# A change to a kernel

A Trainium2 kernel in raw Bass. Each change is traced through the code before it is run; then its result is given, and at the end why.

## The inputs

From the reference program:

~~~python
D_MODEL = 1024
BATCH = 1
SEQ = 1024
DEPTH = 1
D_MIX = D_MODEL
POOL_WIDTH = D_MIX // 4
POOL_WINDOWS = (2, 4, 8, 16)
N_POOL_GROUPS = len(POOL_WINDOWS)
POOL_GROUP_DIM = POOL_WIDTH // N_POOL_GROUPS
SSD_WIDTH = D_MIX - POOL_WIDTH
SSD_HEAD_DIM = 64
SSD_HEADS = SSD_WIDTH // SSD_HEAD_DIM
SSD_GROUPS = 4
SSD_HEADS_PER_GROUP = SSD_HEADS // SSD_GROUPS
SSD_STATE = 128
SSD_CONV = 4
SSD_CHUNK = 128
SSD_CONV_DIM = SSD_WIDTH + 2 * SSD_GROUPS * SSD_STATE
IN_PROJ_DIM = POOL_WIDTH + SSD_WIDTH + SSD_CONV_DIM + SSD_HEADS
N_EXPERT_GROUPS = 4
EXPERTS_PER_GROUP = 8
N_EXPERTS = N_EXPERT_GROUPS * EXPERTS_PER_GROUP
TOP_K = 2
EXPERT_FF = 512
MOE_BLOCK = 128
NORM_EPS = 1e-6
N_MIXERS = 4
HEAD_DIM = 64
N_Q_HEADS = D_MODEL // HEAD_DIM
N_KV_HEADS = 4
GQA_GROUP = N_Q_HEADS // N_KV_HEADS
ATTN_Q_DIM = N_Q_HEADS * HEAD_DIM
ATTN_KV_DIM = N_KV_HEADS * HEAD_DIM
ATTN_IN_DIM = ATTN_Q_DIM + 2 * ATTN_KV_DIM
SWA_WINDOW = 128
SWA_BLOCK = 128
MOBA_BLOCK = 256
def setup_inputs(seed=0):
    out = dict(first_inputs(seed))
    for name, value in second_inputs(seed + 1).items():
        if name != "x":
            out[name + "_2"] = value
    return out
def setup_inputs(seed=0):
    import zlib
    import numpy as np
    out = dict(_drawn_inputs(seed))
    spreads = {}
    factors = {'b_group': 6.06,
     'b_router': 4.984,
     'norm_mix_2': 5.799,
     'norm_ffn_2': 4.076,
     'swa_sinks_2': 31.464}
    for name, (base, spread) in spreads.items():
        noise = np.random.default_rng([zlib.crc32(name.encode()), seed]).standard_normal(out[name].shape)
        drawn = base * np.exp(spread * noise) if base else spread * noise
        out[name] = __import__('jax').numpy.asarray(drawn.astype(out[name].dtype))
    for name, factor in factors.items():
        out[name] = (out[name] * factor).astype(out[name].dtype)
    return out
~~~

## The kernel

This version passes the check below. Parts that the changes do not touch are left out, as marked.

~~~python
from contextlib import ExitStack, contextmanager
import concourse.bass as bass
from concourse import mybir
import numpy as np
ALU = mybir.AluOpType
ACT = mybir.ActivationFunctionType
AX = mybir.AxisListType
F32 = mybir.dt.float32
F32R = mybir.dt.float32r
I32 = mybir.dt.int32
P = 128
T = 1024
D = 1024
KT = D // P
NT = T // P
HALF = 512
POOL_T, SSD_T, CONV_T = 2, 6, 14
CONV = 4
HEADS, HD, GROUPS, STATE = 12, 64, 4, 128
# ... lines 20 to 22 left out
EG, EPG = 4, 8
NE = EG * EPG
FF = 512
TOK = 32
CT = P // TOK
NGRP = -(-(2 * T // TOK + NE - 1) // CT)
# ... lines 29 to 35 left out
EPS = 1e-6
# ... lines 37 to 49 left out
CONSTS = {}
# ... lines 51 to 56 left out
class Lane:
    def __init__(self, stage, key):
        self.stage, self.key = stage, key
        self.sem = stage.sem("n_" + key)
        self.count, self.i, self.per, self.base, self.loops = CREDIT, None, 0, 0, 0
    def start(self, eng):
        self.e = eng
        eng.sem_inc(self.sem, CREDIT)
        return eng
    def at(self):
        return self.count if self.i is None else self.i * self.per + self.count
    def __call__(self, ins, name=None):
        ins.then_inc(self.sem, 1)
# ... lines 70 to 73 left out
    def settle(self):
        self.e.wait_ge(self.sem, self.at())
# ... lines 76 to 86 left out
        self.stage.marks[key] = self.count - start
        self.count = start + trips * self.per
        self.per = 0
class Stage:
# ... lines 91 to 101 left out
    def sb(self, name, shape, dt=F32):
        return self.ctx.enter_context(self.nc.sbuf_tensor(f"{self.name}_{name}", shape, dt))
    def ps(self, name, shape, dt=F32):
        return self.ctx.enter_context(self.nc.psum_tensor(f"{self.name}_{name}", shape, dt))
    def sem(self, name):
        self.sems.append(self.ctx.enter_context(self.nc.semaphore(f"{self.name}_{name}")))
        return self.sems[-1]
    def block(self):
        return self.nc.Block()
    def wait(self, eng, lane, name, i=None):
        count, per, trips = self.counts.get((self.name, lane.key, name), (CREDIT + 1, 0, 0))
        if trips and i is None:
            i = trips - 1
        eng.wait_ge(lane.sem, count + per * i if trips and per else count)
class Steps:
    def __init__(self, st, lead, owner):
        self.lead, self.owner = lead, owner
        self.sem = {n: st.sem("s_" + n) for names in owner.values() for n in names}
    def start(self, e, eng):
        for n in self.owner[eng]:
            e.sem_inc(self.sem[n], self.lead)
    def done(self, ins, name):
        ins.then_inc(self.sem[name], 1)
    def skip(self, e, name):
        e.sem_inc(self.sem[name], 1)
    def wait(self, e, name, step):
        e.wait_ge(self.sem[name], step + (self.lead + 1))
class Gemm:
    def __init__(self, st, kt=KT, psum=True):
        self.st = st
        self.raw = st.sb("w_raw", [P, 2, kt * P])
        self.hi = st.sb("w_hi", [P, 2, kt * P], F32R)
        self.lo = st.sb("w_lo", [P, 2, kt * P], F32R)
        if psum:
            self.banks()
        self.s_loaded = [st.sem(f"w_loaded{b}") for b in range(2)]
        self.s_first, self.s_hi, self.s_split, self.s_mult, self.s_emptied = (
            st.sem(n) for n in ("w_first_hi", "w_hi", "w_split", "w_mult", "w_emptied"))
    def banks(self):
        self.acc = [self.st.ps(f"acc{b}", [P, T]) for b in range(2)]
    def load(self, sp, i, base, b, src, kt=KT):
        sp.wait_ge(self.s_split, 2 * i + (base + b + 1))
        sp.dma_start(self.raw[:, b, 0:kt * P], src).then_inc(self.s_loaded[b], 16)
    def split(self, pool, i, base, b, kt=KT):
        raw, hi, lo = (x[:, b, 0:kt * P] for x in (self.raw, self.hi, self.lo))
        pool.wait_ge(self.s_loaded[b], 16 * i + 16 * (base // 2 + 1))
        pool.wait_ge(self.s_mult, 2 * i + (base + b + 1))
        pool.nop(nofuse=True)
        pool.tensor_copy(hi, raw).then_inc(self.s_hi, 1)
        pool.wait_ge(self.s_hi, 2 * i + (base + b + 1))
        pool.tensor_tensor(lo, raw, hi.bitcast(F32), ALU.subtract).then_inc(self.s_split, 1)
    def first(self, sp=None, by=None, srcs=()):
        for b in range(2):
            if sp:
                sp.dma_start(self.raw[:, b, :], srcs[b]).then_inc(self.s_loaded[b], 16)
            if by:
                if b == 0:
                    by.sem_inc(self.s_split, 2)
                by.wait_ge(self.s_loaded[b], 16)
                by.nop(nofuse=True)
                by.tensor_copy(self.hi[:, b, :], self.raw[:, b, :]).then_inc(self.s_first, 1)
                by.wait_ge(self.s_first, b + 1)
                by.tensor_tensor(self.lo[:, b, :], self.raw[:, b, :], self.hi[:, b, :].bitcast(F32), ALU.subtract).then_inc(self.s_split, 1)
    def after_first(self, pool):
        pool.wait_ge(self.s_split, 4)
        pool.sem_inc(self.s_hi, 2)
    def mult(self, pe, i, base, b, xh, xl, kt=KT, hs=(0, HALF), before=None, to=None):
        pe.wait_ge(self.s_split, 2 * i + (base + b + 3))
        pe.wait_ge(self.s_emptied, 2 * i + (base + b + 1))
        for h in hs:
            o = self.acc[b][:, h:h + HALF] if to is None else self.acc[b][:, to:to + HALF]
            for k in range(kt):
                if before and h == hs[0]:
                    before(k)
                for t, (w, x) in enumerate(((self.hi, xh), (self.hi, xl), (self.lo, xh))):
                    m = pe.matmul(o, w[:, b, k * P:(k + 1) * P], x[:, k, h:h + HALF],
                                  start=(k == 0 and t == 0), stop=(k == kt - 1 and t == 2))
        m.then_inc(self.s_mult, 1)
    def ready(self, eng, i, base, b):
        eng.wait_ge(self.s_mult, 2 * i + (base + b + 3))
    def empty(self, ins):
        return ins.then_inc(self.s_emptied, 1)
    def emptied(self, eng, i, base, b):
        eng.wait_ge(self.s_emptied, 2 * i + (base + b + 3))
def tile_of(x, i, b=0, step=2):
    return x[:, bass.ds(step * i + b, 1), :].rearrange("p a t -> p (a t)")
class Kernel:
    def __init__(self, nc, ins, out, counts, marks):
        self.nc, self.ins, self.out, self.counts, self.marks = nc, ins, out, counts, marks
    def clear_sems(self, e):
        for s in self.done_sems:
            e.sem_clear(s)
    def stage(self, name):
        return Stage(self.nc, name, self.counts, self.marks)
    def build(self, upto=None):
        nc = self.nc
        with ExitStack() as ctx:
# ... lines 199 to 201 left out
            self.mod = sb("mod", [P, 48])
            self.x = sb("x_res", [P, KT, T])
            self.acc_sq = sb("acc_sq", [P, T])
            self.tables(sb)
            self.xt_dram = nc.dram_tensor("xt_scratch", (P, KT, T), F32).ap()
            self.h_dram = nc.dram_tensor("h_scratch", (T, D), F32).ap()
            self.y_dram = nc.dram_tensor("y_scratch", (NGRP * P, D), F32).ap()
            with nc.sbuf_tensor("xh_mix", [P, KT, T], F32R) as self.xh, nc.sbuf_tensor("xl_mix", [P, KT, T], F32R) as self.xl:
# ... lines 210 to 216 stand in the diff
                self.raw = self.weights.sb("raw", [P, RING, 2 * D])
                self.xg, self.idx = self.weights.sb("xg", [P, D]), self.weights.sb("idx", [P, 1], I32)
                self.s_w = [self.weights.sem(f"w{p}") for p in range(UT // 2)]
                self.s_idx, self.s_g = self.weights.sem("idx"), self.weights.sem("gathered")
                self.route()
                self.experts()
            self.xh = sb("xh", [P, KT, T], F32R)
            self.xl = sb("xl", [P, KT, T], F32R)
# ... lines 225 to 227 left out
    def col(self, name, k=0, n=1):
        a = COLS[name].start + k
        return self.cols[:, a:a + n]
    def const(self, name, rows=P):
        at = CONSTS[name]
        if at.start >= NEARLY:
            return self.late[0:rows, at.start - NEARLY:at.stop - NEARLY]
        return self.consts[0:rows, at]
    def rstd(self, st, sq_sum, total, rstd, name="rstd", after=None):
        def pe(e):
            after(e)
            for h in range(0, T, HALF):
                m = e.matmul(total[:, h:h + HALF], self.const("ones"), sq_sum[:, h:h + HALF], start=True, stop=True)
            st.pe(m, name + "_sum")
        def dve(e):
            st.wait(e, st.pe, name + "_sum")
            st.dve(e.tensor_scalar(rstd[:, :], total[:, :], 1.0 / D, EPS, ALU.mult, ALU.add))
            st.dve.settle()
            st.dve(e.reciprocal(rstd[:, :], rstd[:, :]), name + "_inv")
        def act(e):
            st.wait(e, st.dve, name + "_inv")
            st.act(e.activation(rstd[:, :], rstd[:, :], ACT.Sqrt), name)
        return pe, dve, act
    def scale_split(self, st, rstd, scale, shift, tmp, rstd_name):
        lanes = {0: st.dve, 1: st.dve if shift is not None else st.pool}
        def lo(e, k):
            st.wait(e, st.act, f"hi{k}")
            hi, out, t = self.xh[:, k, :].bitcast(F32), self.xl[:, k, :], tmp[:, k % 4, :]
            if shift is None:
                ins = e.tensor_tensor(out, t, hi, ALU.subtract)
            else:
                ins = e.scalar_tensor_tensor(out, t, shift[:, k:k + 1], hi, ALU.add, ALU.subtract)
            lanes[k % 2](ins, f"lo{k}")
        def dve(e):
            for k in range(KT + 1):
                if k < KT:
                    if k >= 4:
                        st.wait(e, lanes[k % 2], f"lo{k - 4}")
                    elif k == 0:
                        st.wait(e, st.act, rstd_name)
                    st.dve(e.scalar_tensor_tensor(tmp[:, k % 4, :], self.x[:, k, :], scale[:, k:k + 1], rstd[:, :],
                                                  ALU.mult, ALU.mult), f"scaled{k}")
                if k >= 1 and lanes[(k - 1) % 2] is st.dve:
                    lo(e, k - 1)
        def act(e):
            if shift is not None:
                st.wait(e, st.dve, "mod")
            for k in range(KT):
                st.wait(e, st.dve, f"scaled{k}")
                if shift is None:
                    st.act(e.activation(self.xh[:, k, :], tmp[:, k % 4, :], ACT.Copy), f"hi{k}")
                else:
                    st.act(e.activation(self.xh[:, k, :], tmp[:, k % 4, :], ACT.Identity, bias=shift[:, k:k + 1]), f"hi{k}")
        def pool(e):
            for k in range(1, KT, 2) if shift is None else ():
                lo(e, k)
        return dve, act, pool
    def sum_squares(self, st, sq, acc, ready, each=lambda e, k: None):
        def act(e):
            ready(e)
            for k in range(KT):
                if k >= 2:
                    st.wait(e, st.dve, f"sq_added{k - 2}")
                each(e, k)
                st.act(e.activation(sq[:, k % 2, :], self.x[:, k, :], ACT.Square), f"sq{k}")
        def dve(e, ks=range(KT)):
            for k in ks:
                st.wait(e, st.act, f"sq{k}")
                if k == 0:
                    st.dve(e.tensor_copy(acc[:, :], sq[:, 0, :]), "sq_added0")
                else:
                    st.dve.settle()
                    st.dve(e.tensor_tensor(acc[:, :], acc[:, :], sq[:, k % 2, :], ALU.add), f"sq_added{k}")
        return act, dve
    def modulation(self, st, wa, silu_c, s_wa, first, trips, per=3):
        s_ada = st.sem("ada")
# ... lines 304 to 307 left out
        def dve(e, i):
            for k in range(per):
                e.wait_ge(s_wa[k], 16 * i + 16)
                e.scalar_tensor_tensor(wa[k], wa[k], 1.0, silu_c[:, :], ALU.mult, ALU.mult,
                                       accum_out=self.mod[:, bass.ds(per * i + (first + k), 1)]).then_inc(s_ada, 1)
# ... lines 313 to 319 left out
            st.dve(e.tensor_scalar(self.mod[:, one], self.mod[:, one], 1.0, None, ALU.add), "mod")
        return load, dve, finish, s_ada
    def prepare(self):
        ins = self.ins
        with self.stage("prep") as st:
            xtok = st.sb("xtok", [P, 4, D])
            wa, silu_c = st.sb("wa", [P, 6, D]), st.sb("silu_c", [P, D])
            sq, acc, rstd, tmp = st.sb("sq", [P, 2, D]), st.sb("acc", [P, T]), st.sb("rstd", [P, T]), st.sb("tmp", [P, 4, T])
            turned = [st.ps(f"turned{b}", [P, D]) for b in range(2)]
            total = st.ps("total", [P, T])
            s_cols, s_c, s_out = st.sem("cols"), st.sem("c"), st.sem("xt_out")
            s_x, s_wa = [st.sem(f"x{b}") for b in range(4)], [st.sem(f"wa{b}") for b in range(6)]
            rstd_pe, rstd_dve, rstd_act = self.rstd(st, acc, total, rstd, after=lambda e: st.wait(e, st.dve, "sum3"))
            sc_dve, sc_act, sc_pool = self.scale_split(st, rstd, self.mod[:, 8:16], self.mod[:, 0:8], tmp, "rstd")
            ada_load, ada_dve, ada_finish, s_ada = self.modulation(st, [wa[:, k, :] for k in range(6)], silu_c, s_wa, 0, MOD_FIRST // 2, per=6)
            with st.block() as blk:
                @blk.sync
                def _(e):
                    e.dma_start(self.cols[:, :], ins["cols"]).then_inc(s_cols, 16)
                    e.dma_start(self.consts[:, :], ins["consts"][:, 0:NEARLY]).then_inc(s_cols, 16)
                    with e.Fori(0, NT // 4) as i:
                        for b in range(4):
                            st.wait(e, st.pe, f"turn{b}", i - 1)
                            e.dma_start(xtok[:, b, :], ins["x"][4 * i + b]).then_inc(s_x[b], 16)
# ... lines 344 to 350 left out
                def _(e):
                    st.pe.start(e)
                    e.wait_ge(s_cols, 32)
                    with st.pe.loop(NT // 4) as i:
                        for b in range(4):
                            e.wait_ge(s_x[b], 16 * i + 16)
                            st.wait(e, st.act, f"xt{(b - 2) % 4}", i if b >= 2 else i - 1)
                            for k in range(KT):
                                m = e.transpose(turned[b % 2][:, k * P:(k + 1) * P], xtok[:, b, k * P:(k + 1) * P], self.const("ident"))
                            st.pe(m, f"turn{b}")
                    rstd_pe(e)
# ... lines 362 to 378 left out
                def _(e):
# ... lines 380 to 382 left out
                    with st.dve.loop(NT // 4) as i:
                        for b in range(4):
                            st.wait(e, st.act, f"sq{b}", i)
# ... lines 386 to 395 left out
                def _(e):
                    st.pool.start(e)
                    sc_pool(e)
            self.done_sems = st.sems
    def mixer_in(self):
        ins, nc = self.ins, self.nc
        self.keep = ExitStack()
        sb = lambda n, s: self.keep.enter_context(nc.sbuf_tensor(n, s, F32))
        self.xbc = sb("xbc", [P, CONV_T, T])
        self.zs = self.x[:, 0:SSD_T, :]
# ... lines 406 to 409 left out
        with self.stage("in") as st:
# ... lines 411 to 429 left out
            with st.block() as blk:
                @blk.sync
                def _(e):
                    g.first(sp=e, srcs=[W[b] for b in range(2)])
                    e.dma_start(c_rows, ins["c_rows"]).then_inc(s_c, 16)
                    self.clear_sems(e)
                    with e.Fori(0, N_SILU + N_Z - 1) as i:
                        for b in range(2):
                            g.load(e, i, 2, b, W[2 * i + (2 + b)])
                        ada_load(e, i)
                    ada_load(e, N_SILU + N_Z - 1)
                    e.dma_start(wpool[:, :, :], ins["w_pool"]).then_inc(s_wp, 16)
                    for j, (b, base) in enumerate(TAIL):
                        g.load(e, 0, base, b, W[BD + j])
                @blk.gpsimd
                def _(e):
                    st.pool.start(e)
                    g.after_first(e)
                    with e.Fori(0, N_SILU + N_Z - 1) as i:
                        for b in range(2):
                            g.split(e, i, 2, b)
                    for b, base in TAIL:
                        g.split(e, 0, base, b)
# ... lines 453 to 487 left out
                def _(e):
# ... lines 489 to 528 left out
                    for j in range(POOL_T):
                        for h in range(2):
                            st.wait(e, st.pe, f"pool{j}{h}")
                            st.act(e.activation(self.xh[:, j, h * HALF:(h + 1) * HALF], mix[h][:, :], ACT.Copy,
                                                scale=self.col("pool_scale", j)), f"pool_hi{j}{h}")
                @blk.vector
                def _(e):
# ... lines 536 to 583 left out
                    for j in range(POOL_T):
# ... lines 585 to 597 left out
                        for half, src in ((0, s), (1, r)):
                            rows = slice(64 * half, 64 * half + 64)
                            first = self.consts[rows, CONSTS["pool_first"].start + 16 * j:CONSTS["pool_first"].start + 16 * j + 16]
                            inv = self.consts[rows, CONSTS["pool_inv"].start + j:CONSTS["pool_inv"].start + j + 1]
# ... lines 602 to 612 left out
    def ssd(self):
        ins, xbc = self.ins, self.xbc
        with self.stage("ssd") as st:
# ... lines 616 to 630 left out
            s_sel, s_fill, s_zeros, s_state0 = (st.sem(n) for n in ("sel", "fill", "zeros", "state0"))
# ... lines 632 to 639 left out
            steps = Steps(st, 4, {"pe": ("x_turned", "b_turned", "cb", "bc", "y", "states"),
# ... lines 641 to 643 left out
            done, wait = steps.done, steps.wait
# ... lines 645 to 650 left out
            with st.block() as blk:
                @blk.sync
                def _(e):
                    e.dma_start(sel[:, :], ins["sel"]).then_inc(s_sel, 16)
                    self.clear_sems(e)
                    e.wait_ge(s_zeros, 1)
                    with e.Fori(2 * T // P, NGRP) as i:
                        e.dma_start(self.y_dram[bass.ds(i * P, P), :].rearrange("p (a d) -> p a d", a=2), zeros.unsqueeze(1).to_broadcast([P, 2, HALF])).then_inc(s_fill, 16)
                    e.wait_ge(s_fill, 16 * (NGRP - 2 * T // P))
# ... lines 660 to 771 left out
                def _(e):
# ... lines 773 to 787 left out
                    def decay_cb(c, b):
                        wait(e, "exp_seg", c)
                        wait(e, "cbm", c)
                        done(e.tensor_tensor(groups(m[b], CH), groups(m[b], CH),
                                             heads(cbm, CH).unsqueeze(2).to_broadcast([P, GROUPS, HPG, CH]), ALU.mult), "m")
# ... lines 793 to 807 left out
                        if more:
                            x_dt(c + 1)
                    e.memset(state[:, :], 0.0).then_inc(s_state0, 1)
                    e.memset(zeros, 0.0).then_inc(s_zeros, 1)
                    e.wait_ge(s_state0, 1)
                    x_dt(0)
                    arguments(0, 0)
# ... lines 815 to 906 stand in the diff
                            g.split(e, i, 2, b)
                @blk.tensor
# ... lines 909 to 923 stand in the diff
                        else:
                            route(k - 1)
                    st.pe(route(KT - 1), "logits")
# ... lines 927 to 933 stand in the diff
                            st.wait(e, st.dve, f"added{k - 2}")
                        st.act(e.activation(sq[:, k % 2, :], x[:, k, :], ACT.Square), f"sq{k}")
                        e.dma_start(self.xt_dram[:, k, :], x[:, k, :]).then_inc(self.s_spill, 16)
                @blk.vector
# ... lines 938 to 950 stand in the diff
                        g.empty(e.scalar_tensor_tensor(x[:, k, :], g.acc[k % 2][:, :], self.mod[:, 16 + k:17 + k], x[:, k, :], ALU.mult, ALU.add))
                        st.wait(e, st.act, f"sq{k}")
                        st.dve.settle()
                        st.dve(e.tensor_tensor(acc[:, :], acc[:, :], sq[:, k % 2, :], ALU.add), f"added{k}")
                        if k == 0:
                            st.wait(e, st.pe, "shifted")
# ... lines 957 to 962 stand in the diff
        self.expert_of = sb("expert_of", [P, NTAB], I32)
        self.end_of = sb("end_of", [P, NE], I32)
        self.groups = sb("groups", [P, 1], I32)
        self.rows = sb("rows", [P, NGRP + 2], I32)
        self.w_route, self.b_route = sb("w_route", [P, KT, EG + NE]), sb("b_route", [P, EG + NE])
        self.lg = self.w_route[:, :, :].rearrange("p k r -> p (k r)")
    def route(self):
        ins, nc, x = self.ins, self.nc, self.x
        R, NB = EG + NE, NGRP + 2
        with self.stage("route") as st:
            htok = st.sb("htok", [P, 2, D])
            root = st.sb("root", [P, NT])
            self.late, s_late = st.sb("late", [P, NCONST - NEARLY]), st.sem("late")
            one_p = st.sb("one_p", [P, 2 * NT, P])
            turned = [st.ps(f"turned{b}", [P, D]) for b in range(2)]
            ranks, small = st.ps("ranks", [P, HALF]), st.ps("small", [P, HALF])
            s_h = [st.sem(f"h{b}") for b in range(2)]
            W = {}
            def buf(name, *shape):
                n = int(np.prod(shape))
# ... lines 983 to 994 left out
            with st.block() as blk:
                @blk.sync
                def _(e):
                    e.dma_start(self.late[:, :], ins["consts"][:, NEARLY:NCONST]).then_inc(s_late, 16)
                    for n in range(2 * NPAIR):
                        o, p = n // NPAIR, n % NPAIR
                        if o:
                            e.wait_ge(self.s_w[p], 16 * o)
                        e.dma_start(self.raw[:, n, :].rearrange("p (a d) -> p a d", a=2), self.expert_pair(o, p)).then_inc(self.s_w[p], 16)
                    e.wait_ge(self.s_spill, 16 * KT)
# ... lines 1005 to 1033 left out
                def _(e):
# ... lines 1035 to 1038 left out
                    st.wait(e, st.dve, "inv")
# ... lines 1040 to 1052 left out
                def _(e):
                    st.wait(e, st.dve, "rows")
                    e.tensor_copy(self.idx[:, :], self.rows[:, 0:1]).then_inc(self.s_idx, 1)
                    e.wait_ge(self.s_idx, 1)
                    for b in range(2):
                        e.wait_ge(s_h[b], 16 * (NT // 2) + 16)
                    e.nop(nofuse=True)
                    e.indirect_dma_start(out=self.xg[:, :], out_offset=None, in_=self.h_dram,
                                         in_offset=bass.IndirectOffsetOnAxis(ap=self.idx[:, 0:1], axis=0)).then_inc(self.s_g, 16)
                @blk.vector
                def _(e):
# ... lines 1064 to 1071 left out
                    def first_largest(v, n, onehot, most):
                        eq, low = buf(f"eq{n}", NT, n), buf("low", NT)
# ... lines 1074 to 1150 left out
                    do(e.tensor_copy(self.rows[:, :], small[:, NT:NT + NB]), "rows")
# ... lines 1152 to 1163 left out
    def experts(self):
# ... lines 1165 to 1169 left out
        with self.stage("moe") as st:
# ... lines 1171 to 1189 left out
            rows = lambda j: slice(TOK * j, TOK * (j + 1))
# ... lines 1191 to 1208 left out
            def copy_x(e, k, g):
                e.wait_ge(s_xturn, g + 1)
                scale, shift = self.mod[:, 32:40], self.mod[:, 24:32]
# ... lines 1212 to 1219 left out
            with st.block() as blk:
# ... lines 1221 to 1268 left out
                def _(e):
# ... lines 1270 to 1303 left out
                    def group(g, unit, first=False):
# ... lines 1305 to 1321 left out
                def _(e):
# ... lines 1323 to 1335 left out
                    def group(g, unit, first=False):
# ... lines 1337 to 1372 left out
                def _(e):
                    n = ngroups(e)
                    e.sem_inc(s_yout, 2)
                    def gated(v, u):
# ... lines 1377 to 1382 left out
                    def group(g, unit, first=False):
# ... lines 1384 to 1410 left out
    def middle(self):
        x, ins = self.x, self.ins
        self.keep = ExitStack()
# ... lines 1414 to 1416 left out
        with self.stage("mid") as st:
# ... lines 1418 to 1420 left out
            sq = st.sb("sq", [P, 2, KT * P])
            rows = [self.acc_sq[:, :].rearrange("p (r t) -> p r t", r=2), st.sb("rows1", [P, 2, HALF])]
# ... lines 1423 to 1426 left out
            sums, spread = st.ps("sums", [P, HALF]), st.ps("spread", [P, HALF])
# ... lines 1428 to 1432 left out
            with st.block() as blk:
                @blk.sync
                def _(e):
                    g.first(sp=e, srcs=[W[b] for b in range(2)])
                    with e.Fori(0, QKV // 2 - 1) as i:
                        for b in range(2):
                            g.load(e, i, 2, b, W[2 * i + (2 + b)])
                    with e.Fori(0, QKV // 2) as i:
                        for b in range(2):
                            g.load(e, i, QKV, b, W[2 * i + b])
# ... lines 1443 to 1522 left out
                def _(e):
                    st.act.start(e)
                    e.preload_act_table(ACT.Sqrt)
                    def scale(n):
# ... lines 1527 to 1569 left out
                def _(e):
# ... lines 1571 to 1573 left out
                    fw, gate = self.col("final_norm_w", 0, KT), self.mod[:, 40:48]
# ... lines 1575 to 1586 left out
                    def low(h, ks):
                        for k in ks:
                            st.wait(e, st.act, f"hi{h}{k}")
                            st.dve(e.scalar_tensor_tensor(self.xl[:, k, half(h)], x[:, k, half(h)], fold[:, k:k + 1],
                                                          self.xh[:, k, half(h)].bitcast(F32), ALU.mult, ALU.subtract), f"lo{h}{k}")
# ... lines 1592 to 1659 left out
    def attention(self):
        qkv, QT, G4 = self.qkv, Q_HEADS * HD // P, Q_HEADS // KV_HEADS
        K0, V0 = QT, QT + 2
        LEAD = 2 * KV_HEADS
        with self.stage("att") as st:
# ... lines 1665 to 1682 left out
            steps = Steps(st, LEAD, owner)
# ... lines 1684 to 1703 left out
                def _(e):
                    e.dma_start(dist[:, :, :], self.ins["dist"]).then_inc(s_dist, 16)
# ... lines 1706 to 1833 left out
                        done(e.tensor_tensor(esink[:, j, :], neg[:, j, :], nsink[:, j, :], ALU.subtract), "shift")
# ... lines 1835 to 1863 left out
    def tail(self):
        x, acc_sq, ins = self.x, self.acc_sq, self.ins
        ah, al = self.xh, self.xl
        HT, LASTW = NT // 2, FF_PARTS[-1]
        with self.stage("ff") as st:
            g = Gemm(st)
            yh, yl = st.sb("yh", [P, KT, T], F32R), st.sb("yl", [P, KT, T], F32R)
            rstd, a, gs = (st.sb(n, [P, T]) for n in ("rstd", "a", "gs"))
            sq = gs
            rt = st.sb("rt", [P, NT])
            total = st.ps("total", [P, T])
# ... lines 1875 to 1878 left out
            parts, base, wide = [], KT, 0
# ... lines 1880 to 1886 left out
            halves = [(h, j) for h in range(2) for j in range(KT)]
            span = lambda h: slice(HALF * h, HALF * (h + 1))
            with st.block() as blk:
# ... lines 1890 to 1911 left out
                def _(e):
                    g.after_first(e)
                    with e.Fori(0, KT // 2 - 1) as i:
                        for b in range(2):
                            g.split(e, i, 2, b)
                    for n, w, at, b_up, b_down in parts:
                        with e.Fori(0, w) as i:
                            for b in range(2):
                                g.split(e, i, b_up, b)
                        with e.Fori(0, KT if n == len(parts) - 1 else KT // 2) as i:
                            for b in range(2):
                                g.split(e, i, b_down, b, kt=w)
                @blk.tensor
                def _(e):
                    st.pe.start(e)
                    e.sem_inc(g.s_mult, 2)
# ... lines 1928 to 1971 left out
                def _(e):
# ... lines 1973 to 1998 left out
                    def root(h):
                        st.wait(e, st.dve, f"inv{h}")
# ... lines 2001 to 2020 left out
                def _(e):
                    st.dve.start(e)
                    e.sem_inc(g.s_emptied, 2)
                    g.first(by=e)
                    st.dve(e.memset(acc_sq[:, :], 0.0))
                    with st.dve.loop(KT // 2) as i:
                        for b in range(2):
# ... lines 2028 to 2034 left out
                            st.wait(e, st.act, f"sq{b}", i)
# ... lines 2036 to 2038 left out
                    st.wait(e, st.act, "rstd")
                    for n, w, at, b_up, b_down in parts:
                        with st.dve.loop(w) as i:
# ... lines 2042 to 2050 left out
                            st.wait(e, st.act, f"hi{n}", i)
# ... lines 2052 to 2067 left out
                    for h, j in halves:
# ... lines 2069 to 2071 left out
                        st.wait(e, st.act, f"sq{h}{j}")
# ... lines 2073 to 2080 left out
def layout(a):
# ... lines 2082 to 2085 left out
    u, z, xbc, dt = np.split(first, [256, 1024, 2816], axis=1)
# ... lines 2087 to 2097 left out
    cols[:, COLS["d_skip"]] = per_tile(np.repeat(a["d_skip"][0], HD))
    cols[:, COLS["pool_scale"]] = per_tile(a["pool_scale"][0])
    cols[:, COLS["ssd_norm_w"]] = per_tile(a["ssd_norm_w"][0])
# ... lines 2101 to 2104 left out
    cols[:, COLS["router_b"]] = np.concatenate([a["b_group"][0], a["b_router"][0]])[None]
# ... lines 2106 to 2108 left out
    k = np.arange(P)
    consts = np.zeros((P, NCONST), f)
    consts[:, CONSTS["ident"]] = np.eye(P)
    consts[:, CONSTS["ones"]] = 1
    consts[:, CONSTS["upto"]] = k[:, None] <= k[None]
    consts[:, CONSTS["before"]] = k[:, None] < k[None]
    window = np.array([[2, 4], [8, 16]])[:, k // 64].T
    consts[:, CONSTS["pool_first"]] = (window[:, :, None] / np.minimum(np.arange(1, 17), window[:, :, None])).reshape(P, 32)
    consts[:, CONSTS["pool_inv"]] = 1.0 / window
    consts[:, CONSTS["iota8"]] = np.arange(8)
    consts[:, CONSTS["iota128"]] = np.arange(P)
    consts[:, CONSTS["group_steps"]] = np.arange(NGRP) * CT
    consts[:, CONSTS["tokid"]] = k[:, None] + P * np.arange(NT)
# ... lines 2122 to 2128 stand in the diff
    for g in range(4):
        wpool[64 * (g % 2):64 * (g % 2) + 64, g // 2, 64 * (g % 2):64 * (g % 2) + 64] = a["w_pool"][0, g]
    down = a["ffn_w_down_2"][0]
# ... lines 2132 to 2138 stand in the diff
        "c_rows": np.tile(a["c"][0].reshape(1, D), (P, 1)),
        "w_in": tiles(np.concatenate([xbc, z, dt, pad, u], axis=1)),
        "w_pool": wpool,
        "w_out": tiles(a["w_out"][0]),
        "w_route": np.ascontiguousarray(np.concatenate([a["w_group"][0], a["w_router"][0]], 1).reshape(KT, P, EG + NE).transpose(1, 0, 2)),
        "w13": np.ascontiguousarray(a["w13"][0]), "w2": np.ascontiguousarray(a["w2"][0]),
        "w_qkv": tiles(wqkv),
# ... lines 2146 to 2149 left out
def program(nc, shapes, counts):
    ins = {k: nc.dram_tensor(f"in_{k}", s, F32, kind="ExternalInput").ap() for k, s in shapes.items()}
# ... lines 2152 to 2155 left out
def kernel(**inputs):
    import concourse.bacc as bacc
    from concourse.bass_utils import run_bass_kernel_spmd
    arrays = layout({k: np.asarray(v) for k, v in inputs.items()})
    shapes = {k: v.shape for k, v in arrays.items()}
    counts = {}
    for _ in range(3):
# ... lines 2163 to 2166 left out
~~~

## The check

Each version is built for the chip and then run in the instruction-level simulator with its race detector on. The run must end, and the outputs must be finite and agree with the reference within bounds. A version can fail by a data race, a semaphore race, a deadlock, NaN or inf, wrong values, a read of memory that it has not written, or a refusal by the build. The simulator fills memory that was never written with NaN and refuses most reads of bytes that still belong to an earlier tile. The race detector takes semaphore waits and drains, with what follows from them, as order. Queue order serves between TensorE's matmuls and transposes, except in the row-tile case below; on another engine it does not order a compute instruction's write after an earlier compute instruction's read, whatever the distance. It also counts as data races, when nothing orders them, two engines on one PSUM bank and 32-partition quadrant, reads included; two matmuls from different row tiles of one tiling mode into one bank and quadrant; and two Pool instructions in which different Q7 cores both read or both write the same 16 partitions, the cores being counted from each operand's start partition. A wait on an engine's compute instruction covers its earlier compute instructions. Most reads of SBUF or PSUM bytes last written under another tensor's name are refused, padding included.

## Change 1, to the kernel above

~~~diff
--- before.py
+++ after.py
@@ -210,7 +210,6 @@
                 self.prepare()
                 self.mixer_in()
                 self.ssd()
-                self.gate_norm()
                 self.s_spill = ctx.enter_context(nc.semaphore("x_spilled"))
                 self.mixer_out()
             with self.stage("moew") as self.weights:
@@ -815,92 +814,43 @@
                     decay_cb(0, 0)
                     chunks(e, body)
             self.done_sems = st.sems
-    def gate_norm(self):
-        xbc, zs = self.xbc, self.zs
-        with self.stage("gate") as st:
-            member = st.sb("member", [P, SSD_T, GROUPS])
-            member_t = st.sb("member_t", [GROUPS, SSD_T, P])
-            rstd, tmp = st.sb("rstd", [GROUPS, T]), st.sb("tmp", [P, 2, T])
-            group_sum = st.ps("group_sum", [GROUPS, T])
-            total = [st.ps(f"total{b}", [P, T]) for b in range(2)]
-            s_member = st.sem("member")
-            with st.block() as blk:
-                @blk.sync
-                def _(e):
-                    self.clear_sems(e)
-                    e.dma_start(member[:, :, :], self.ins["member"]).then_inc(s_member, 16)
-                    e.dma_start(member_t[:, :, :], self.ins["member_t"]).then_inc(s_member, 16)
-                @blk.tensor
-                def _(e):
-                    st.pe.start(e)
-                    e.wait_ge(s_member, 32)
-                    for j in range(SSD_T):
-                        st.wait(e, st.act, f"sq{j}")
-                        for h in range(0, T, HALF):
-                            k = e.matmul(group_sum[:, h:h + HALF], member[:, j, :], zs[:, j, h:h + HALF], start=(j == 0), stop=(j == SSD_T - 1))
-                    st.pe(k, "group_sum")
-                    st.wait(e, st.act, "rstd")
-                    for j in range(SSD_T):
-                        if j >= 2:
-                            st.wait(e, st.dve, f"normed{j - 2}")
-                        for h in range(0, T, HALF):
-                            k = e.matmul(total[j % 2][:, h:h + HALF], member_t[:, j, :], rstd[:, h:h + HALF], start=True, stop=True)
-                        st.pe(k, f"spread{j}")
-                @blk.scalar
-                def _(e):
-                    st.act.start(e)
-                    for j in range(SSD_T):
-                        st.wait(e, st.dve, f"gated{j}")
-                        st.act(e.activation(zs[:, j, :], xbc[:, SSD_T + j, :], ACT.Square), f"sq{j}")
-                    st.wait(e, st.dve, "inv")
-                    st.act(e.activation(rstd[:, :], rstd[:, :], ACT.Sqrt), "rstd")
-                    for j in range(SSD_T):
-                        st.wait(e, st.dve, f"normed{j}")
-                        st.act(e.activation(self.xh[:, POOL_T + j, :], tmp[:, j % 2, :], ACT.Copy), f"hi{j}")
-                @blk.gpsimd
-                def _(e):
-                    st.pool.start(e)
-                    for j in range(SSD_T):
-                        st.wait(e, st.act, f"hi{j}")
-                        st.pool(e.tensor_tensor(self.xl[:, POOL_T + j, :], tmp[:, j % 2, :],
-                                                self.xh[:, POOL_T + j, :].bitcast(F32), ALU.subtract), f"lo{j}")
-                @blk.vector
-                def _(e):
-                    st.dve.start(e)
-                    for j in range(SSD_T):
-                        y = xbc[:, SSD_T + j, :]
-                        st.dve(e.scalar_tensor_tensor(y, xbc[:, j, :], self.col("d_skip", j), y, ALU.mult, ALU.add))
-                        st.dve.settle()
-                        st.dve(e.tensor_tensor(y, y, zs[:, j, :], ALU.mult), f"gated{j}")
-                    st.wait(e, st.pe, "group_sum")
-                    st.dve(e.tensor_scalar(rstd[:, :], group_sum[:, :], GROUPS / (SSD_T * P), EPS, ALU.mult, ALU.add))
-                    st.dve.settle()
-                    st.dve(e.reciprocal(rstd[:, :], rstd[:, :]), "inv")
-                    for j in range(SSD_T):
-                        st.wait(e, st.pe, f"spread{j}")
-                        if j >= 2:
-                            st.wait(e, st.pool, f"lo{j - 2}")
-                        st.dve(e.scalar_tensor_tensor(tmp[:, j % 2, :], xbc[:, SSD_T + j, :], self.col("ssd_norm_w", j),
-                                                      total[j % 2][:, :], ALU.mult, ALU.mult), f"normed{j}")
-        self.keep.close()
     def mixer_out(self):
         x, acc, ins = self.x, self.acc_sq, self.ins
+        xbc, zs, Q = self.xbc, self.zs, T // 4
         R = EG + NE
         with self.stage("mixout") as st:
             g = Gemm(st)
-            sq, wide, wr = st.sb("sq", [P, 2, T]), st.sb("wide", [P, KT, P]), st.sb("wr", [P, KT, R])
+            wide, wr = st.sb("wide", [P, KT, P]), st.sb("wr", [P, KT, R])
+            sq = xbc[:, 0:2, :]
+            member, member_t = st.sb("member", [P, SSD_T, 32]), st.sb("member_t", [P, SSD_T, P])
+            rstd = st.sb("rstd", [P, Q])
             logits, shifted = st.ps("logits", [P, HALF]), st.ps("shifted", [P, HALF])
-            s_x, s_wr = st.sem("x"), st.sem("wr")
+            group_sum = logits[:, 0:Q]
+            total = [a.rearrange("p (b x) -> p b x", b=2)[:, :, 0:Q] for a in (st.ps("total", [P, T])[:, :], g.acc[1][:, :])]
+            s_x, s_wr, s_member = st.sem("x"), st.sem("wr"), st.sem("member")
+            halves = [slice(h * HALF, (h + 1) * HALF) for h in range(2)]
+            steps = [(h, j) for h in range(2) for j in range(SSD_T)]
+            y = lambda h, j: xbc[:, SSD_T + j, halves[h]]
             with st.block() as blk:
                 @blk.sync
                 def _(e):
+                    e.dma_start(member[:, :, :], ins["member"]).then_inc(s_member, 16)
+                    e.dma_start(member_t[:, :, :], ins["member_t"]).then_inc(s_member, 16)
                     g.first(sp=e, srcs=[ins["w_out"][b] for b in range(2)])
                     e.dma_start(wr[:, :, :], ins["w_route"]).then_inc(s_wr, 16)
+                    self.clear_sems(e)
                     with e.Fori(0, KT // 2 - 1) as i:
                         for b in range(2):
                             g.load(e, i, 2, b, ins["w_out"][2 * i + (2 + b)])
                 @blk.gpsimd
                 def _(e):
+                    st.pool.start(e)
+                    st.pool(e.memset(acc[:, :], 0.0))
+                    e.wait_ge(s_wr, 16)
+                    scale, shift = self.mod[:, 32:40], self.mod[:, 24:32]
+                    st.pool(e.tensor_tensor(self.w_route[:, :, :], wr[:, :, :], scale.unsqueeze(2).to_broadcast([P, KT, R]), ALU.mult))
+                    for k in range(KT):
+                        st.pool(e.tensor_scalar(wide[:, k, :], self.const("ones"), shift[:, k:k + 1], None, ALU.mult), "wide")
                     g.after_first(e)
                     with e.Fori(0, KT // 2 - 1) as i:
                         for b in range(2):
@@ -909,15 +859,45 @@
                 def _(e):
                     st.pe.start(e)
                     e.sem_inc(g.s_mult, 2)
+                    e.wait_ge(s_member, 32)
+                    for j in range(SSD_T):
+                        st.wait(e, st.act, f"gate_sq{j}")
+                        for q in range(4):
+                            m = e.matmul(group_sum[32 * q:32 * q + 32, :], member[:, j, :], zs[:, j, q * Q:(q + 1) * Q],
+                                         start=(j == 0), stop=(j == SSD_T - 1), tile_position=(0, 32 * q))
+                    st.pe(m, "group_sum")
+                    st.wait(e, st.act, "rstd")
+                    for n, (h, j) in enumerate(steps):
+                        if n >= 2:
+                            st.wait(e, st.dve, "normed%d%d" % steps[n - 2])
+                        for q in range(2):
+                            rows = slice(64 * h + 32 * q, 64 * h + 32 * q + 32)
+                            m = e.matmul(total[n % 2][:, q, :], member_t[rows, j, :], rstd[rows, :],
+                                         start=True, stop=True, tile_position=(64 * h + 32 * q, 0))
+                        st.pe(m, f"spread{h}{j}")
+                    def first_product():
+                        e.wait_ge(g.s_split, 3)
+                        e.wait_ge(g.s_emptied, 1)
+                        for h in range(2):
+                            for k in range(KT):
+                                if k >= POOL_T:
+                                    st.wait(e, st.dve, f"lo{h}{k - POOL_T}")
+                                for t, (w, xs) in enumerate(((g.hi, self.xh), (g.hi, self.xl), (g.lo, self.xh))):
+                                    m = e.matmul(g.acc[0][:, halves[h]], w[:, 0, k * P:(k + 1) * P], xs[:, k, halves[h]],
+                                                 start=(k == 0 and t == 0), stop=(k == KT - 1 and t == 2))
+                        m.then_inc(g.s_mult, 1)
                     def route(k):
                         g.emptied(e, k // 2, 0, k % 2)
                         for t in range(NT):
                             m = e.matmul(logits[:, t * R:(t + 1) * R], x[:, k, t * P:(t + 1) * P], self.w_route[:, k, :], start=(k == 0 and t == 0), stop=(k == KT - 1 and t == NT - 1))
                         return m
                     for k in range(KT):
-                        g.mult(e, k // 2, 0, k % 2, self.xh, self.xl)
+                        if k:
+                            g.mult(e, k // 2, 0, k % 2, self.xh, self.xl)
+                        else:
+                            first_product()
                         if k == 0:
-                            st.wait(e, st.dve, "wide")
+                            st.wait(e, st.pool, "wide")
                             for j in range(KT):
                                 m = e.matmul(shifted[:, 0:R], wide[:, j, :], wr[:, j, :], start=(j == 0), stop=(j == KT - 1))
                             st.pe(m, "shifted")
@@ -927,7 +907,16 @@
                 @blk.scalar
                 def _(e):
                     st.act.start(e)
+                    for j in range(SSD_T):
+                        st.wait(e, st.dve, f"gated{j}")
+                        st.act(e.activation(zs[:, j, :], xbc[:, SSD_T + j, :], ACT.Square), f"gate_sq{j}")
+                    e.preload_act_table(ACT.Sqrt)
+                    st.wait(e, st.dve, "inv")
+                    st.act(e.activation(rstd[:, :], rstd[:, :], ACT.Sqrt), "rstd")
                     e.dma_start(x[:, :, :], self.xt_dram).then_inc(s_x, 16)
+                    for h, j in steps:
+                        st.wait(e, st.dve, f"normed{h}{j}")
+                        st.act(e.activation(self.xh[:, POOL_T + j, halves[h]], y(h, j), ACT.Copy), f"hi{h}{j}")
                     for k in range(KT):
                         g.emptied(e, k // 2, 0, k % 2)
                         if k >= 2:
@@ -938,13 +927,26 @@
                 def _(e):
                     st.dve.start(e)
                     e.sem_inc(g.s_emptied, 2)
+                    for j in range(SSD_T):
+                        st.dve(e.scalar_tensor_tensor(xbc[:, SSD_T + j, :], xbc[:, j, :], self.col("d_skip", j), xbc[:, SSD_T + j, :], ALU.mult, ALU.add))
+                        st.dve.settle()
+                        st.dve(e.tensor_tensor(xbc[:, SSD_T + j, :], xbc[:, SSD_T + j, :], zs[:, j, :], ALU.mult), f"gated{j}")
+                    st.wait(e, st.pe, "group_sum")
+                    st.dve(e.tensor_scalar(rstd[:, :], group_sum, GROUPS / (SSD_T * P), EPS, ALU.mult, ALU.add))
+                    st.dve.settle()
+                    st.dve(e.reciprocal(rstd[:, :], rstd[:, :]), "inv")
                     g.first(by=e)
-                    st.dve(e.memset(acc[:, :], 0.0))
-                    e.wait_ge(s_wr, 16)
-                    scale, shift = self.mod[:, 32:40], self.mod[:, 24:32]
-                    st.dve(e.tensor_tensor(self.w_route[:, :, :], wr[:, :, :], scale.unsqueeze(2).to_broadcast([P, KT, R]), ALU.mult))
-                    for k in range(KT):
-                        st.dve(e.tensor_scalar(wide[:, k, :], self.const("ones"), shift[:, k:k + 1], None, ALU.mult), "wide")
+                    def low(h, j):
+                        st.wait(e, st.act, f"hi{h}{j}")
+                        st.dve(e.tensor_tensor(self.xl[:, POOL_T + j, halves[h]], y(h, j), self.xh[:, POOL_T + j, halves[h]].bitcast(F32), ALU.subtract), f"lo{h}{j}")
+                    for n, (h, j) in enumerate(steps):
+                        st.wait(e, st.pe, f"spread{h}{j}")
+                        yq = y(h, j).rearrange("p (b x) -> p b x", b=2)
+                        st.dve(e.scalar_tensor_tensor(yq, yq, self.col("ssd_norm_w", j), total[n % 2], ALU.mult, ALU.mult), f"normed{h}{j}")
+                        if n:
+                            low(*steps[n - 1])
+                    low(*steps[-1])
+                    st.wait(e, st.pool, "wide")
                     e.wait_ge(s_x, 16)
                     for k in range(KT):
                         g.ready(e, k // 2, 0, k % 2)
@@ -957,6 +959,7 @@
                             st.dve(e.tensor_tensor(self.b_route[:, :], shifted[:, 0:R], self.cols[:, COLS["router_b"]], ALU.add))
                     st.wait(e, st.pe, "logits")
                     st.dve(e.tensor_copy(self.lg, logits[:, 0:NT * R]))
+        self.keep.close()
     def tables(self, sb):
         self.slots = sb("slots", [P, 2 * NT], I32)
         self.gates = sb("gates", [P, 2 * NT])
@@ -2122,7 +2125,7 @@
     sel = np.zeros((HEADS, HEADS, P), f)
     sel[np.arange(HEADS), np.arange(HEADS)] = 1
     group = np.arange(SSD_T * P).reshape(SSD_T, P) // (SSD_T * P // GROUPS)
-    member = (group.T[:, :, None] == np.arange(GROUPS)).astype(f)
+    member = (group.T[:, :, None] == np.arange(32)).astype(f)
     d = P + k[:, None] - np.arange(2 * P)[None]
     ok = (d >= 0) & (d < P)
     wpool = np.zeros((P, POOL_T, P), f)
@@ -2132,7 +2135,7 @@
     at = np.cumsum((0,) + FF_PARTS) * P
     return {
         "cols": cols, "consts": consts, "sel": sel.reshape(HEADS, -1), "member": member,
-        "member_t": np.ascontiguousarray(member.transpose(2, 1, 0)),
+        "member_t": np.tile(np.ascontiguousarray(member.transpose(2, 1, 0)), (4, 1, 1)),
         "dist": np.stack([np.where(ok, -d, 0), np.where(ok, 0, -BIG)], 1).astype(f),
         "x": np.ascontiguousarray(a["x"][0]).reshape(NT, P, D),
         "w_ada": np.ascontiguousarray(a["w_ada"][0].T).reshape(-1, P, D),
~~~

### Trace

1. Diff in order.
 - `build`: the `gate_norm()` call goes.
 - `gate_norm`: its stage, PSUM tensors, semaphores and `self.keep.close()` go.
 - `mixer_out` allocations: `sq` becomes `xbc[:, 0:2, :]`. New are `member` [P,6,32], `member_t` [P,6,128], `rstd` [P,256], PSUM `total` [P,1024] and `s_member`. `group_sum` is a view of `logits`, the second `total` a view of `g.acc[1]`.
 - Sync: two member DMAs and `clear_sems`.
 - Pool: takes the `acc` memset, `w_route` and `wide` from Vector.
 - PE: column-tiled sums, row-tiled spreads, `first_product`.
 - ACT: squares, root, later load of `x`, high halves.
 - Vector: gating, inverse, in-place norm, low halves.
 - `keep.close()` moves to the end of `mixer_out`; `layout` pads `member` to 32 and tiles `member_t` by 4.

2. Space. PSUM: `acc0`, `acc1` take 4 banks, `logits` and `shifted` 2, `total` 2, which is exactly 8. In SBUF `xbc` (56 KiB) stays alive. The stage adds Gemm 24, `wide` 4, `wr` 1.1, `member` 0.75, `member_t` 3 and `rstd` 1, about 34 KiB. With x 32, xh 32, xl 32, `acc_sq` 4 and `xbc` 56 the sum is about 190 KiB before small tables. The "in" stage already holds those same large tensors plus a Gemm and modulation buffers. The total is not within a few KiB of 208, though the left-out tables prevent an exact figure.

3. Data layout. `member` is [128,6,32], its transpose [32,6,128], tiled to [128,6,128]; both match their tiles. Columns 4 to 31 are zero, so those rows of `group_sum` are 0, then EPS, then 1e6, then a root of 1000. Do they leak into the spread? The matching `member_t` rows are zero and 1000 is finite, so they add 0.

4. Group sums. For j=0, q=0..3, output `group_sum[32*q:32*q+32, :]` starts at partitions 0, 32, 64, 96, and `tile_position=(0, 32 * q)` matches. K is 128, so row position 0 is right. Do the four starts wipe each other in one bank? The Trainium skill's PSUM page gives the zero region as bank times quadrants written; each q owns its quadrant. j=0 starts, j=3 adds, j=5 stops. Every `zs[:, j, ...]` follows `gate_sq{j}`.

5. Spreads. n=0 is (0,0): q=0 reads rows 0:32, q=1 rows 32:64. n=6 is (1,0): rows 64:96 and 96:128. n=11 is (1,5) with the same rows. Row 32*(2h+q) holds token quarter 2h+q, and `yq` splits half h into two 256-token blocks, so tokens line up. Do two row tiles meet in one bank? `rearrange(... b=2)` gives x=512 fp32, exactly one bank, so q=0 and q=1 have separate banks. n=4 and n=6 share `total` with different row tiles; n=6 waits `normed04`, and Vector issued that after waiting `spread04`. n=5 and n=7 close likewise.

6. `g.acc[1]` as scratch. Its credit, `sem_inc(g.s_emptied, 2)`, lets the k=1 product through at once, since it waits for 2. Can it overwrite a spread not yet read? PE first runs `first_product`, whose last waits reach `lo15`. Vector issues `low(*steps[-1])` after `normed15`, and a wait on a compute instruction covers earlier compute instructions of that engine. `acc[0]`, written meanwhile, is in other banks.

7. Product k=0. `mult` would wait `s_split` 0+0+0+3=3 and `s_emptied` 1; `first_product` waits the same values. h=0,k=2 waits `lo00`, k=7 waits `lo05`; h=1,k=7 waits `lo15`. k=0,1 read pool channels finished in "in". It increments `s_mult` once, to 3, as `ready` for k=0 needs. A `lo` follows its `hi`, so both operands are covered.

8. `logits` reuse. Vector reads `group_sum` before "inv"; PE proceeds only after ACT "rstd", which waits "inv". Route's first matmul, k=0,t=0, has start over all 128 partitions and clears the old bits; t=1 then overwrites. No stale sum remains.

9. `x` against `zs`. ACT issues `e.dma_start(x[:, :, :], self.xt_dram)` over memory that `zs` aliases. Vector reads `zs` in gating, ACT squares into it, PE reads it. ACT has waited "inv", which follows `group_sum`, which follows `gate_sq5`, which follows `gated5`. All users are finished before the DMA. Vector waits `s_x` 16 before reading x; ACT's later reads follow `emptied`. The spill to `xt_dram` follows the same wait.

10. Vector in place. The first op of gating writes y, `settle()` orders the multiply. The norm writes y again: are ACT's square read and Vector's own earlier read ordered? Both lie behind Vector's wait on `group_sum`. Step n normalises, then `low` handles n-1 after `hi`; the slices differ. The norm takes only one tensor input from PSUM, which the Trainium skill's PSUM page allows. `rstd` has `settle()` before the reciprocal and "inv" before the root.

11. `sq` in `xbc[:, 0:2]`. Vector read tiles 0 and 1 at gating. ACT's first write follows `g.emptied(e, 0, 0, 0)`, value 3, met only by a Vector instruction after all that. The norm's y is in tiles 6 to 11, disjoint.

12. Pool. All new operands are SBUF, none PSUM; every operand starts at partition 0, so cores keep their partitions. `w_route` and `wide` follow `s_wr` 16. PE waits pool "wide" before `shifted` and before `route(0)`. Does the wait reach only the first of eight uses of that name? The passing code recorded it in the same loop with the same PE wait, and the lane's recording lines are left out. The key is new only in its lane. Vector's first `acc` read also waits "wide", and the memset precedes it in the lane's count.

13. Waiting cycles. Vector needs `group_sum`, which needs gating, ACT's squares and the member DMAs. `first(by=e)` needs DMAs only. PE spread n needs `normed` n-2; Vector `normed` n needs spread n; ACT `hi` n needs `normed` n; `low` n-1 needs `hi` n-1. No edge goes backward. Pool waits `s_wr`, then `s_split` 4, which is 2 plus Vector's two low halves. Sync's first reload waits 3.

14. Semaphores. `s_member` takes two DMAs and its only wait is for the full 32. `clear_sems` still clears ssd's list once, in the stage following ssd, after that block ended. Some lines of `Stage` are left out; "in" also clears the prior stage's list after its own first DMAs.

15. Lifetime. `keep.close()` comes after the stage's block. The spill DMAs still outstanding read `x`, not `xbc`, so freeing `xbc` harms nothing.

16. Weighing. No fault was found. The riskiest new access is the second spread buffer in `g.acc[1]`, closed by `st.wait(e, st.dve, f"lo{h}{k - POOL_T}")` in `first_product`; next is the DMA over `zs`, closed by ACT's wait on "inv". Residual doubt lies in left-out allocation and tile-position rules of the build. The forecast is a pass.

Verdict before the run: it passes the check (chance of passing: 87 in 100).

### Result

The version passed the check. It also gave the right result on a Trainium2 chip.

## Why change 1 passed

A near version failed with a data race:

~~~text
RaceCondition: Single-core race (core 0)
READ(acc_sq) without proper synchronization with prior op WRITE(acc_sq) which is Pool instruction #88, but this READ is only synchronized with Pool instructions through #87.
Prior Instruction I-2254 :  PL Memset out=[dt.float32@acc_sq_set:[[1024, 128], [1, 1024]]] mode=Const constant=0  update:S[mixout_n_pool]++1
Current Instruction I-3022 : DVE TensorTensor wait:S[mixout_n_dve]>=438 out=[dt.float32@acc_sq_set:[[1024, 128], [1, 1024]]] in=[dt.float32@acc_sq_set:[[1024, 128], [1, 1024]], dt.float32@xbc_set:[[14336, 128], [1, 1024]]] op=AluOpType.add  update:S[mixout_n_dve]++1
~~~

From that version to this one:

~~~diff
--- before.py
+++ after.py
@@ -947,4 +947,5 @@
                             low(*steps[n - 1])
                     low(*steps[-1])
+                    st.wait(e, st.pool, "wide")
                     e.wait_ge(s_x, 16)
                     for k in range(KT):
~~~

The easiest place to break was the accumulator. `st.pool(e.memset(acc[:, :], 0.0))` now runs on Pool, while Vector still reads `acc` in the first `added0`. `st.dve.settle()` orders only Vector's own lane. What orders the pair is Vector's `st.wait(e, st.pool, "wide")`: every "wide" instruction follows the memset on Pool, and the check's rule is that a wait on an engine's compute instruction covers its earlier compute instructions.

Nothing else does it. For k=0 Vector waits `g.ready`, but `first_product` raises `s_mult` before PE reaches its own Pool wait. ACT's waits up to `sq0`, `emptied` included, are all met by Vector instructions, and ACT has no wait on `s_x`. `st.wait(e, st.pe, "shifted")` would carry the Pool order, but it stands after `added0`. In the code before the change the memset was on Vector, before the same settle.

The near version lacks only the Vector wait. Its message names the pair: Pool Memset I-2254, instruction #88, against the DVE TensorTensor add I-3022 on `acc_sq`, synchronized with Pool only through #87, so just short of the memset. The rule comes from the check, and the message applies it. The near version on a chip: not run. The passing version gave the right result there.

The trace in hindsight. The forecast was right. Step 12 decided it: "Vector's first `acc` read also waits "wide"", with the memset earlier on Pool. Step 13 left that Vector-to-Pool edge out of its cycle list; it closes, because "wide" needs only `s_wr`. Step 16 ranked the `g.acc[1]` scratch as riskiest, which is also closed, yet the near version broke at the memset. Recounts agree: 8 PSUM banks, about 34 and 190 KiB, `s_mult` 3, `s_split` 4. Steps 2, 12 and 14 rested partly on left-out lines (tables and "in" buffers, lane recording, `Stage`). The pass settles their doubts about space and clearing, and step 16's about tile positions.

To carry over. When an initialising write moves to another engine, find the first access of those bytes on the old engine and check that a wait reaching the new writer stands before it; a settle on the old engine's lane, or a transitive wait placed after that access, does not cover it.
